# A change to a kernel

A Trainium2 kernel in raw Bass. Each change is traced through the code before it is run; then its result is given, and at the end why.

## The inputs

From the reference program:

~~~python
D_MODEL = 1024
BATCH = 1
SEQ = 512
DEPTH = 1
MIX_WIDTH = D_MODEL
ATTN_WIDTH = MIX_WIDTH // 2
SSM_WIDTH = MIX_WIDTH - ATTN_WIDTH
HEAD_DIM = 64
N_HEADS = ATTN_WIDTH // HEAD_DIM
DILATED_BRANCHES = ((128, 1), (512, 4), (2048, 16))
BLOCK = 128
SSM_GROUP = 16
N_SSM_GROUPS = SSM_WIDTH // SSM_GROUP
STATE_DIM = 64
D_FF = 2816
IN_WIDTH = 3 * ATTN_WIDTH + SSM_WIDTH
NORM_EPS = 1e-6
DT_MIN = 1e-3
DT_MAX = 1e-1
DEPTH_2 = 2
D_MIX = D_MODEL
D_POOL = D_MIX // 2
D_HGRN = D_MIX - D_POOL
POOL_WINDOWS = (2, 4, 8, 16)
N_POOL_GROUPS = len(POOL_WINDOWS)
POOL_GROUP_DIM = D_POOL // N_POOL_GROUPS
HGRN_HEADS = 4
HGRN_HEAD_DIM = D_HGRN // HGRN_HEADS
CHUNK = 64
D_IN = D_POOL + 4 * D_HGRN
D_FF_2 = ((8 * D_MODEL // 3 + 127) // 128) * 128
ALPHA = (2.0 * DEPTH_2) ** 0.25
BETA = (8.0 * DEPTH_2) ** -0.25
LN_EPS = 1e-5
RMS_EPS = 1e-6
_drawn_inputs = setup_inputs
def setup_inputs(seed=0):
    out = dict(first_inputs(seed))
    for name, value in second_inputs(seed + 1).items():
        if name != "x":
            out[name + "_2"] = value
    return out
def setup_inputs(seed=0):
    import zlib
    import numpy as np
    out = dict(_drawn_inputs(seed))
    spreads = {}
    factors = {'a_re': 64.0,
     'b_glu': 8.0,
     'ffn2_post_g': 3.235,
     'pool_scale_2': 8.0,
     'hgrn_norm_g_2': 24.543,
     'b_re': 2.845,
     'b_im': 2.882,
     'c_re': 2.846,
     'c_im': 2.725}
    for name, (base, spread) in spreads.items():
        noise = np.random.default_rng([zlib.crc32(name.encode()), seed]).standard_normal(out[name].shape)
        drawn = base * np.exp(spread * noise) if base else spread * noise
        out[name] = __import__('jax').numpy.asarray(drawn.astype(out[name].dtype))
    for name, factor in factors.items():
        out[name] = (out[name] * factor).astype(out[name].dtype)
    return out
~~~

## The kernel

This version passes the check below. Parts that the changes do not touch are left out, as marked.

~~~python
import math
import concourse.bass as bass
from concourse import mybir
P = 128
T = 512
D = 1024
KD = D // P
NF = 2816 // P
F32 = mybir.dt.float32
F32R = mybir.dt.float32r
U8 = mybir.dt.uint8
ALU = mybir.AluOpType
ACT = mybir.ActivationFunctionType
AX_X = mybir.AxisListType.X
MUL, ADD, SUB = ALU.mult, ALU.add, ALU.subtract
ALPHA = 4.0 ** 0.25
# ... lines 17 to 22 stand in the diff
TURN = 3
LEVELS = (0, 1, 2, 4, 8, 16, 32, 64)
COLS = {}
_at = 0
for _name, _n in (("ident", 128), ("g_f1pre", 8), ("g_f1post", 8), ("g_mpre", 8), ("g_mpost", 8),
                  ("g_f2pre", 8), ("g_f2post", 8), ("ln_g", 48), ("ln_b", 48), ("pool_scale", 8),
                  ("lb", 8), ("hg", 2), ("b_glu", 4), ("a_re", 16), ("a_im", 16), ("log_dt", 16),
# ... lines 30 to 41 left out
for _name, _n in (("f1", FFN_TILES), ("f1 out", OUT_TILES), ("m1", MIX1), ("m1 out", MIX1_OUT), ("f2", FFN_TILES),
# ... lines 43 to 46 left out
                  ("b1", FFN_TILES), ("b1 out", OUT_TILES)):
# ... lines 48 to 50 left out
def stream_plan():
# ... lines 52 to 60 left out
    def rows(name, nk, nn):
# ... lines 62 to 84 left out
    def then_inc(self, *a):
        return self
# ... lines 87 to 90 left out
class Steps:
# ... lines 92 to 98 left out
    def sem(self, name):
        if name not in self.sems:
            self.sems[name] = self.nc.alloc_semaphore(name)
        return self.sems[name]
    def done(self, name, *keys, empties=()):
        n = self.count[name] = self.count.get(name, 0) + 1
        if self.counting:
            for key in keys:
                assert key not in self.value, key
                self.value[key] = (name, n)
            for use in empties:
                self.emptied.setdefault(use, []).append((name, n))
        return self.sem(name), 1
    def at(self, key):
        if self.counting:
            return None, 0
        name, n = self.value[key]
        return self.sem(name), n
    def latest(self, name):
        return self.sem(name), self.count.get(name, 0)
    def empty(self, use):
        if self.counting or use is None:
            return []
        return [(self.sem(name), n) for name, n in self.emptied[use]]
class Banks:
# ... lines 124 to 126 left out
        self.before = {}
        self.held = set()
        self.turn = 0
    def take(self, use, hold=False):
        if use in self.of:
            return
        while self.turn % 8 in self.held:
            self.turn += 1
        i = self.turn % 8
        self.turn += 1
        self.of[use], self.before[use], self.had[i] = i, self.had[i], use
        if hold:
            self.held.add(i)
    def let_go(self, use):
        self.held.discard(self.of[use])
def build(nc, x_d, w_d, cst_d, s5_d, att_d, msk_d, out_d):
    n_units = w_d.shape[0]
    S = Steps(nc)
    B = Banks()
    top = [1152]
    def at(name, shape, dt, offset=None):
        size = math.prod(shape[1:]) * (1 if dt == U8 else 4)
        if offset is None:
            offset = top[0]
            top[0] += (size + 31) // 32 * 32
        return nc.alloc_sbuf_tensor_at(name, list(shape), dt, offset=offset)
# ... lines 153 to 163 left out
    whi = at("whi", [P, NS, 1024], F32R)
    o_w = top[0]
    wraw = at("wraw", [P, NS, 1024], F32)
    wlo = at("wlo", [P, NS, 1024], F32R, o_w)
# ... lines 168 to 177 left out
    Rb = at("Rb", [P, T], F32)
# ... lines 179 to 184 left out
    colf = at("colf", [P, 6, 4], F32)
# ... lines 186 to 205 left out
    Y, _ = ar("Y", [P, KD, T], F32)
# ... lines 207 to 210 left out
    PT, _ = ar("PT", [P, 4, T], F32)
# ... lines 212 to 217 left out
    XS, _ = ar("XS", [P, 64, 2, 16], F32)
# ... lines 219 to 228 left out
    FT, _ = ar("FT", [P, 4, T], F32)
    TT, _ = ar("TT", [P, 4 * T], F32)
# ... lines 231 to 235 left out
    PA, _ = ar("PA", [P, 2, 16 + T], F32)
# ... lines 237 to 240 left out
    def bank(use):
        return bank_t[B.of.get(use, 0)]
    def c(name, i=None, n=1):
        a, b = COLS[name]
        return cst[:, a:b] if i is None else cst[:, a + i:a + i + n]
    ident = c("ident")
    def f32(ap):
        return ap.bitcast(F32)
    landed = [S.sem(f"weights{i}") for i in range(NS)]
# ... lines 250 to 255 stand in the diff
    score = tmp[0:4] + [acc, sq]
    NEXT = {"f1": "m1", "m1": "f2", "f2": "a0", "a0": "h0", "h0": "b0", "b0": "a1", "a1": "h1", "h1": "b1"}
    def tensor_program(pe):
# ... lines 259 to 265 stand in the diff
            h = u % NS
            return whi[:, h, t * P:(t + n) * P], wlo[:, h, t * P:(t + n) * P], ends
        def open_bank(use, hold=False):
            B.take(use, hold) if S.counting else None
            for sem, n in S.empty(B.before[use]):
                pe.wait_ge(sem, n)
            return bank(use)
        def signal(ins, keys):
            if keys:
                ins.then_inc(*S.done("matmul", *keys))
        def mm3(b, sh, sl, mh, ml, start, stop, keys):
            pe.matmul(b, sh, mh, start=start, stop=False)
            pe.matmul(b, sl, mh, start=False, stop=False)
            signal(pe.matmul(b, sh, ml, start=False, stop=stop), keys)
        def gemm_group(use, fresh, keys=(), mid=None, idle=0, moving=(Hh, Hl), keep=False):
            mh, ml = moving
            B.take((use, 0), True), B.take((use, 1), True), B.take((use, 2), True), B.take((use, 3), True)
            bs = [bank((use, i)) for i in range(4)]
            tiles = [None] * 4
            keep_on(open_bank((use, 0)), idle)
            for i in range(4):
                hi, lo, ends = tiles[i] = tile()
                if fresh and i == 0:
                    pe.wait_ge(*S.at(("Hh", fresh, 0)))
                if i:
                    open_bank((use, i))
                pe.matmul(bs[i][:, :], hi, mh[:, 0, :], start=True, stop=False)
                pe.matmul(bs[i][:, :], lo, mh[:, 0, :], start=False, stop=False)
            if fresh:
                pe.wait_ge(*S.at(("Hl", fresh, 0)))
            for i in range(4):
                hi, lo, ends = tiles[i]
# ... lines 298 to 300 left out
            for k in range(1, KD):
                last = k == KD - 1
                if fresh and k < FIRST:
                    pe.wait_ge(*S.at(("Hh", fresh, k)))
                    for i in range(4):
                        hi, lo, ends = tiles[i] = tile()
# ... lines 307 to 309 left out
                    for i in range(4):
                        hi, lo, ends = tiles[i]
                        signal(pe.matmul(bs[i][:, :], hi, ml[:, k, :], start=False, stop=False), ends)
                else:
# ... lines 314 to 316 left out
                    for i in range(4):
                        hi, lo, ends = tile()
# ... lines 319 to 325 left out
        def gemm_tokens(use, toks, fresh, mid, idle=0, moving=(Hh, Hl)):
# ... lines 327 to 330 left out
            for k in range(KD):
                hi, lo, ends = tile(4)
                last = k == KD - 1
# ... lines 334 to 348 left out
        def row(use, nk, mh, ml, hk, lk, fresh, keys=(), mid=None):
            b = open_bank(use, True)
            for k in range(nk):
                hi, lo, ends = tile()
# ... lines 353 to 360 left out
        def half_rows(st, hk, lk, mid=None):
            mh, ml = hi_lo.get(st, (Hh, Hl))
            for nb in range(4):
                b = open_bank((st, "row", nb), True)
                for k in range(4):
                    hi, lo, ends = tile()
# ... lines 367 to 372 left out
        def rest_rows(st, hk, lk, mid=None):
            mh, ml = hi_lo.get(st, (Hh, Hl))
            for nb in range(4):
                b = bank((st, "row", nb))
                for k in range(4, 8):
                    hi, lo, ends = tile()
# ... lines 379 to 391 left out
        def keep_on(b, n):
            for _ in range(n):
                pe.matmul(b[:, :], identr[:, :], identr[:, :].unsqueeze(1).to_broadcast([P, 4, P]), start=True,
                          stop=True, skip_group_check=True)
        def col_sums(src, b, first, keys, perm=False):
# ... lines 397 to 402 left out
        def spread(slot, use, made, idle=0):
            b = open_bank(use)
            keep_on(b, idle)
            pe.wait_ge(*S.at(made))
            for m in range(4):
                ins = pe.matmul(b[:, m * P:(m + 1) * P], colf[:, slot, m:m + 1].to_broadcast([P, P]), ident, start=True,
                                stop=True, skip_group_check=True)
            signal(ins, (("full", use),))
        def rms_cols(tag, perm=False):
            b = open_bank((tag, "cols"))
            for name, src in (("acc", acc), ("sq", sq)):
                pe.wait_ge(*S.at((name, tag)))
                for p_ in range(2 if perm else 1):
                    last = name == "sq" and p_ == (1 if perm else 0)
                    col_sums(src[:, :], b, name == "acc" and not p_, (("full", (tag, "cols")),) if last else (), p_ == 1)
        def rms_mid(st, perm=False):
            def mid(k):
                if k == KD - 2:
                    rms_cols(st, perm)
                if k == KD - 1:
                    spread(0, (st, "rms"), ("spread", st))
# ... lines 424 to 428 left out
        def bank_squares(st, k):
            if 0 < k < KD - 1 and S.counting:
                B.take((st, "square", k))
        def out_rms(st, rows):
            for nb in rows:
                bank_squares(st, nb)
            post_norm(st)
        def post_norm(st):
            rms_cols((st, "post"))
            spread(0, (st, "post rms"), ("spread", (st, "post")), 3)
            B.take((st, "x", 0)), B.take((st, "x", 1))
        def ffn_out_rows(st, mid=None):
# ... lines 441 to 443 left out
                yield nb
        def out_ln(st, nk, rows):
            for nb in rows(ln_mid(st, nk)):
                late = nk == KD
                if nb == 3 + late:
                    for k in range(4 + late):
# ... lines 450 to 456 stand in the diff
            col_sums(sq[:, :], bank((st, "sum zz")), False, (("full", (st, "sum zz")),))
            spread(1, (st, "mean"), ("spread", (st, "mean")))
# ... lines 459 to 464 stand in the diff
                    b = open_bank((st, "centre"))
                    pe.wait_ge(*S.at(("z", st, 1)))
                    col_sums(zsum[:, :], b, True, (("full", (st, "centre")),))
                if (nb, k) == ((3, nk // 2 + 1) if nk > KD else (3, 7)):
                    spread(0, (st, "mu"), ("spread", (st, "mu")))
                if nb == 7 and k == nk - 2:
                    for name, src, ready in (("sum z", zsum, ("z", st, 6)), ("sum zz", acc, ("acc", st))):
                        b = open_bank((st, name), True)
                        pe.wait_ge(*S.at(ready))
                        col_sums(src[:, :], b, True, ())
            return mid
        def mixer_1():
            rms = rms_mid("m1", True)
            gemm_tokens("u", lambda h, k, m: h[:, k, m::4], "m1", rms, 9, (Mh, Ml))
            def turn_u(q):
                b = open_bank(("turn u", q))
                for s in range(4):
                    g = 8 * q + 2 * s
                    ins = pe.transpose(b[:, s * P:(s + 1) * P], U2[:, g:g + 2, :, :], ident)
                signal(ins, (("full", ("turn u", q)),))
# ... lines 485 to 529 left out
            def values(d):
# ... lines 531 to 536 left out
                for sb in range(tb + 1):
                    for e in range(2):
                        h = 2 * hp + e
                        ins = pe.matmul(b[64 * e:64 * e + 64, tb * P:(tb + 1) * P], Vt[:, sb, 64 * h:64 * h + 64],
                                        PT[:, (2 * d + e) % 4, sb * P:(sb + 1) * P], start=tb == 0, stop=sb == tb,
                                        skip_group_check=True)
# ... lines 543 to 600 left out
        def mixer_2(st):
# ... lines 602 to 616 left out
            def level(li):
                for h in range(4):
# ... lines 619 to 627 left out
                    for m in range(4):
                        s = slice(m * P, (m + 1) * P)
                        ins = pe.matmul(b[:, s], KS[:, h, s], QP[:, h, s], start=True, stop=True,
                                        skip_group_check=True)
                    signal(ins, (("full", use),))
            def far(n):
                for h in range(4):
# ... lines 635 to 639 left out
                    for a in range(2):
                        if n == P:
                            s, d = slice(2 * a * P, (2 * a + 1) * P), slice((2 * a + 1) * P, (2 * a + 2) * P)
                            ins = pe.matmul(b[:, a * P:(a + 1) * P], KS[:, h, s], QP[:, h, d], start=True, stop=True,
                                            skip_group_check=True)
# ... lines 645 to 692 left out
            for g in range(4):
                b = open_bank((st, "pool", g))
                hi, lo, ends = tile()
# ... lines 696 to 732 left out
    def scalar_program(act):
        next_hi = [0]
# ... lines 735 to 737 left out
        def hi(u):
            next_hi[0] = u + 1
            act.wait_ge(landed[u % NS], 16 * (u // NS + 1))
            act.activation(whi[:, u % NS, :], wraw[:, u % NS, :], ACT.Copy).then_inc(*S.done("weights_hi", ("hi", u)))
        def table(func):
            act.activation(epsc[:, 3:4], epsc[:, 0:1], func)
        def split_hi(st, k, src, scale=1.0):
# ... lines 745 to 767 left out
        def rms_mid(st, k, n=4):
# ... lines 769 to 785 left out
        def ffn(st, rms, arena_free, side=None, tmp_free=()):
            for j in range(0, NF, 2):
# ... lines 788 to 813 left out
                for i in range(2):
                    act.wait_ge(*S.at(("product", st, j + i)))
                    act.activation(Ah[:, j + i, :], tmp[2 + i][:, :], ACT.Copy).then_inc(
# ... lines 817 to 819 left out
        def square(st, k, src):
            for sem, n in S.empty(B.before.get((st, "square", k))):
                act.wait_ge(sem, n)
            act.activation(bank((st, "square", k))[:, :], src, ACT.Square).then_inc(
                *S.done("squares", ("square", st, k)))
        def out_rms(st, nk, ends, y_free, before):
            for nb in range(KD):
# ... lines 827 to 833 left out
                if nb == KD - 1:
                    table(ACT.Sqrt)
                    act.wait_ge(*S.at(("full", (before, "cols"))))
# ... lines 837 to 840 left out
                act.activation(Y[:, nb, :], row, ACT.Copy).then_inc(
                    *S.done("rows_out", ("Y", st, nb), empties=[(st, "row", nb)]))
                if nb < KD - 1:
                    act.wait_ge(*S.at(("Y", st, nb)))
                if nb == 0:
                    act.wait_ge(*S.at(("full", (before, "cols"))))
                    act.activation(acc[:, :], Y[:, nb, :], ACT.Square).then_inc(
# ... lines 848 to 850 left out
        def post_norm(st, then, g, small_free):
# ... lines 852 to 854 left out
            for k in range(KD):
# ... lines 856 to 862 left out
                if k == 4:
                    hi_to(START[then] + 8)
        def out_ln(st, nk, ends, then, li, acc_free, used):
            late = nk == KD
            for nb in range(KD):
                if nb == 3 + late:
# ... lines 869 to 873 left out
                    act.activation(MUb[:, :], bank((st, "mu"))[:, :], ACT.Copy).then_inc(
                        *S.done("scales", ("mu", st), empties=[(st, "mu")]))
# ... lines 876 to 878 left out
                if nb == 3 + late:
                    act.wait_ge(*S.at(("Y centred", st, 0)))
                    act.wait_ge(*S.at(acc_free))
                    act.activation(acc[:, :], Y[:, 0, :], ACT.Square).then_inc(*S.done("squares", ("acc 0", st)))
                    for k in range(1, 4):
                        act.wait_ge(*S.at(("Y centred", st, k)))
                        square(st, k, Y[:, k, :])
                if nb > 3:
                    act.wait_ge(*S.at(("Y", st, nb)))
                    if nb < KD - 1:
                        square(st, nb, Y[:, nb, :])
                    else:
                        act.activation(sq[:, :], Y[:, nb, :], ACT.Square).then_inc(*S.done("squares", ("sq", st)))
# ... lines 892 to 897 stand in the diff
            for k in range(KD):
                lg, lb_ = c("ln_g", li * 8 + k), c("ln_b", li * 8 + k)
                act.wait_ge(*S.at(("normed", st, k)))
                if then:
                    act.activation(Hh[:, k, :], Y[:, k, :], ACT.Identity, scale=lg, bias=lb_).then_inc(
                        *S.done("moving_hi", ("Hh", then, k)))
                act.activation(X[:, k, :], Y[:, k, :], ACT.Identity, scale=lg, bias=lb_).then_inc(
                    *S.done("rows_out", ("X", st, k)))
                if then and k == 4:
                    hi_to(START[then] + 8)
        def s5_small():
            yield
            def S_(i):
                return sp5[:, i, :]
            act.activation(S_(0), c("log_dt"), ACT.Exp).then_inc(*S.done("s5_act", "dt"))
            yield
            act.wait_ge(*S.at("dt a"))
            act.activation(S_(3), S_(1), ACT.Exp).then_inc(*S.done("s5_act", "magnitude"))
            yield
            yield
            act.wait_ge(*S.at("angle"))
            act.activation(S_(6), S_(5), ACT.Sin, scale=0.5).then_inc(*S.done("s5_act", "sine"))
            act.activation(S_(7), S_(5), ACT.Sin, scale=-0.5, bias=epsc[:, 2:3]).then_inc(*S.done("s5_act", "cosine"))
# ... lines 921 to 923 left out
            for g2 in range(2):
                for ri, src in enumerate((Bre, Bim)):
                    dst = B2.rearrange("p (a g n) -> p a g n", g=2, n=16)[64 * ri:64 * ri + 64, :, g2, :]
                    act.activation(dst, src[64 * g2:64 * g2 + 64, :, :], ACT.Copy).then_inc(
# ... lines 928 to 931 left out
        def turn_w(q):
            act.wait_ge(*S.at(("full", ("turn w", q))))
            for s in range(2):
                src = bank(("turn w", q))[:, s * 256:(s + 1) * 256].rearrange("p (r g q) -> p g r q", r=2, g=2)
                ins = act.activation(W1[:, 2 * q + s, :, :, :], src, ACT.Copy)
            ins.then_inc(*S.done("s5_act", ("W1 act", q), empties=[("turn w", q)]))
        def mixer_1():
# ... lines 939 to 946 left out
            for m in range(4):
                act.activation(U2[:, :, m, :], bank(("u", m))[:, :].rearrange("p (g n) -> p g n", n=16), ACT.Copy,
                               scale=rcol[:, 4 + m:5 + m]).then_inc(*S.done("s5_act", ("U2", m), empties=[("u", m)]))
            def turn_u(q):
                act.wait_ge(*S.at(("full", ("turn u", q))))
                for e in range(2):
                    src = bank(("turn u", q))[64 * e:64 * e + 64, :].rearrange("p (g j s) -> p g j s", g=4, s=2)
# ... lines 954 to 963 left out
            def lags(q):
                act.wait_ge(*S.at(("full", ("lags", q))))
                act.activation(Kr[:, 4 * q:4 * q + 4, :], bank(("lags", q))[:, :].rearrange("p (s n) -> p s n", s=4),
                               ACT.Copy).then_inc(*S.done("s5_act", ("Kr", q), empties=[("lags", q)]))
            for k in range(KD):
# ... lines 969 to 971 left out
                if k == KD - 1:
                    act.wait_ge(*S.at(("full", "v")))
                    for m in range(4):
                        act.activation(Vt[:, m, :], bank(("v", m))[:, :], ACT.Copy, scale=rcol[:, m:m + 1]).then_inc(
# ... lines 976 to 983 left out
            def attention():
                for d in range(-2, 16):
                    for u in (2 * d + 2, 2 * d + 3):
                        if 0 <= u < len(units):
# ... lines 988 to 991 left out
                            act.activation(s, s, ACT.Copy, scale=rcol[:, o + 2:o + 3]).then_inc(
# ... lines 993 to 1063 left out
        def mixer_2(l, st, arena_free, before):
# ... lines 1065 to 1078 left out
            for h in range(4):
                act.activation(QP[:, h, :], bank(((st, "q"), h))[:, :], ACT.Copy, scale=P ** -0.5).then_inc(
# ... lines 1081 to 1084 left out
            for m in range(4):
                act.activation(V2[:, m, :], bank(((st, "v"), m))[:, :], ACT.Copy).then_inc(
# ... lines 1087 to 1091 left out
            for g in range(4):
                act.activation(U3[:, g, 16:16 + T], bank(((st, "u"), g))[:, :], ACT.Copy).then_inc(
# ... lines 1094 to 1105 left out
            def outputs(h):
                use = (st, "outputs", h)
                act.wait_ge(*S.at(("full", use)))
                act.activation(Oh[:, h, :], bank(use)[:, :], ACT.Copy).then_inc(*S.done("rows_out", ("Oh raw", st, h)))
                act.wait_ge(*S.at(("full", (before, "sum zz") if h < 2 else (st, "head cols", h - 2))))
# ... lines 1111 to 1117 left out
            def pooled_split(g):
# ... lines 1119 to 1121 left out
                act.activation(Ph[:, g, :], tmp[g][:, :], ACT.Copy).then_inc(*S.done("moving_hi", ("Ph", st, g)))
# ... lines 1123 to 1157 left out
                split_hi(so, 4 + h, tmp[h][:, :])
                if h == 1:
                    hi_to(p + 4 + 7)
            hi_to(p + 4 + 15)
            ends = [p + 20 + 4 * (nb + 1) if nb < 4 else p + 36 + KD * (nb - 3) for nb in range(KD)]
            out_ln(so, KD, ends, NEXT[st], 3 * l + 1, ("full", (st, "head cols", 2)), None)
        def row_ends(st):
# ... lines 1165 to 1176 stand in the diff
                hi(2)
        side = s5_small()
        ffn("f1", True, (), side)
        out_rms("f1", NF, row_ends("f1"), ["masks kept"], "f1")
        post_norm("f1", "m1", "g_mpre", ("recip", "f1"))
        mixer_1()
        ffn("f2", True, (("H free", "m1o"),))
        out_rms("f2", NF, row_ends("f2"), [("post a", "m1o")], "f2")
        post_norm("f2", "a0", None, ("recip", "f2"))
        for l in range(2):
            a, h, b = f"a{l}", f"h{l}", f"b{l}"
            ffn(a, False, (("post a", "f2"), ("full", ("f2", "row", 7))) if l == 0 else
                (("X", "b0", 7), ("full", ("b0", "row", 7))), None, ("last product", "b0" if l else "f2"))
# ... lines 1190 to 1194 left out
    def vector_program(dve):
        next_lo = [0]
        slot_of = {}
        def lo_to(tile, late=False):
            while next_lo[0] <= min((tile - 4 if late else tile) // 8 + AHEAD, n_units - 1):
                lo(next_lo[0])
        def lo(u):
            next_lo[0] = u + 1
            if u in pool_lo:
                return
            dve.wait_ge(*S.at(("hi", u)))
            dve.tensor_tensor(wlo[:, u % NS, :], wraw[:, u % NS, :], f32(whi[:, u % NS, :]), SUB).then_inc(
                *S.done("weights_lo", ("lo", u)))
        def split_lo(st, k, src, scale=None, empties=()):
            mh, ml = hi_lo.get(st, (Hh, Hl))
            dve.wait_ge(*S.at(("Hh", st, k)))
            if scale is None:
                ins = dve.tensor_tensor(ml[:, k, :], src, f32(mh[:, k, :]), SUB)
            else:
                ins = dve.scalar_tensor_tensor(ml[:, k, :], src, scale, f32(mh[:, k, :]), MUL, SUB)
# ... lines 1215 to 1220 left out
        def rms_recip(tag, use, n=4):
# ... lines 1222 to 1224 left out
            if n > 4:
                dve.reciprocal(rcol[:, 0:n], small[:, 0:n]).then_inc(*S.done("columns", ("recip", tag)))
        def ffn(st, rms, arena_free, side=None):
            for j in range(0, NF, 2):
# ... lines 1229 to 1238 left out
                if rms:
                    if j == 0:
                        dve.wait_ge(*S.at(("Rb", st)))
                    for i in range(2):
                        if j:
                            dve.wait_ge(*S.at(("product", st, j - 2 + i)))
                        dve.tensor_tensor(tmp[i][:, :], gate[i], Rb[:, :], MUL).then_inc(
# ... lines 1246 to 1256 left out
                for i in range(2):
                    dve.wait_ge(*S.at(("Ah", st, j + i)))
                    dve.tensor_tensor(Al[:, j + i, :], tmp[2 + i][:, :], f32(Ah[:, j + i, :]), SUB).then_inc(
# ... lines 1260 to 1286 left out
        def post_norm(st, then, post_g, pre_g):
            rms_recip((st, "post"), (st, "post rms"))
            dve.wait_ge(*S.at(("full", (st, "post rms"))))
            dve.wait_ge(*S.at(("Y", st, KD - 1)))
            b = bank((st, "post rms"))
            for j in range(2):
                for sem, n in S.empty(B.before.get((st, "x", j))):
                    dve.wait_ge(sem, n)
# ... lines 1295 to 1298 left out
            for k in range(KD):
# ... lines 1300 to 1303 left out
                dve.tensor_tensor(bk[:, :], Y[:, k, :], b[:, :], MUL).then_inc(
# ... lines 1305 to 1317 left out
        def out_ln(st, nk, ends, then, xs, half, y_free, last):
            late = nk == KD
            for nb in range(KD):
# ... lines 1321 to 1342 left out
                dve.scalar_tensor_tensor(Y[:, nb, :], bank((st, "row", nb))[:, :], half, X[:, nb, :], MUL, ADD).then_inc(
                    *S.done("rows", ("Y", st, nb), empties=[(st, "row", nb)]))
                if aside:
                    lo_to(ends[nb] - 1)
                if nb == 3 + late:
                    dve.wait_ge(*S.at(("mu", st)))
                    dve.wait_ge(*S.at(("z", st, 3)))
                    for k in range(4):
                        dve.wait_ge(*S.at(("Y", st, k)))
                        dve.tensor_tensor(Y[:, k, :], Y[:, k, :], MUb[:, :], SUB).then_inc(
                            *S.done("rows", ("Y centred", st, k)))
# ... lines 1354 to 1359 left out
            dve.wait_ge(*S.at(("half col", st)))
            mean = column(1, (st, "mean"))
            dve.scalar_tensor_tensor(mean, z[:, 0:4 * WIDE:WIDE], 1.0 / D, rcol[:, 20:24], MUL, SUB).then_inc(
                *S.done("columns", ("spread", (st, "mean")), empties=[(st, "sum z")]))
            dve.wait_ge(*S.at(("spread", (st, "mean"))))
            dve.tensor_tensor(small[:, 4:8], mean, mean, MUL).then_inc(*S.done("columns", ("mean square", st)))
            dve.wait_ge(*S.at(("full", (st, "sum zz"))))
            dve.wait_ge(*S.at(("mean square", st)))
# ... lines 1368 to 1389 stand in the diff
                    split_lo(then, k - 1, X[:, k - 1, :])
                    if k == 5:
                        lo_to(START[then] + 8)
            if not last:
                dve.wait_ge(*S.at(("X", st, KD - 1)))
                split_lo(then, KD - 1, X[:, KD - 1, :])
        def then_(ins, *keys):
            ins.then_inc(*S.done("s5_dve", *keys))
        def s5_small():
# ... lines 1399 to 1414 left out
            dve.tensor_copy(msk[:, :, :].rearrange("p a b -> p (a b)"),
                            Y[:, 0:2, :].rearrange("p a b -> p (a b)")).then_inc(*S.done("rows", "masks kept"))
# ... lines 1417 to 1510 left out
        def turn_w(q):
            dve.wait_ge(*S.at(("full", ("turn w", q))))
            for s in range(2):
                src = bank(("turn w", q))[:, s * 256:(s + 1) * 256].rearrange("p (r g q) -> p g r q", r=2, g=2)
# ... lines 1515 to 1638 left out
        def mixer_2(l, st):
# ... lines 1640 to 1675 left out
            def level(li):
                if li == 6:
                    decays(7)
                for h in range(4):
# ... lines 1680 to 1683 left out
                    src = bank(use)[:, :].rearrange("p (i t) -> p i t", i=4)
# ... lines 1685 to 1699 left out
                    if h == 0:
                        dve.wait_ge(*S.at("masks kept"))
                    dve.copy_predicated(view, mk, src).then_inc(*S.done("decays", ("Sc", st, li, h), empties=[use]))
                if li != 6:
                    decays(li + 1)
            def pooled(g):
                w = 2 << g
                n = g + 1
                src = PA[:, (n - 1) % 2, :]
                dve.wait_ge(*S.at(("window", st, g)))
                dve.scalar_tensor_tensor(tmp[g][:, :], src[:, 16:16 + T], 1.0 / w, U3[:, g, 16:16 + T], MUL, SUB).then_inc(
                    *S.done("rows", ("pooled body", st, g)))
                dve.tensor_tensor(sq[:, 16 * g:16 * g + 16], src[:, 16:32], c("rcount", 16 * g, 16), MUL).then_inc(
                    *S.done("rows", ("window head", st, g)))
                dve.wait_ge(*S.at(("window head", st, g)))
                dve.tensor_tensor(tmp[g][:, 0:16], sq[:, 16 * g:16 * g + 16], U3[:, g, 16:32], SUB).then_inc(
                    *S.done("rows", ("pooled", st, g)))
            def pooled_split(g):
                dve.wait_ge(*S.at(("Ph", st, g)))
                dve.tensor_tensor(Pl[:, g, :], tmp[g][:, :], f32(Ph[:, g, :]), SUB).then_inc(
# ... lines 1720 to 1778 left out
                if h == 1:
                    lo_to(p + 4 + 7)
            lo_to(p + 4 + 15)
            ends = [p + 20 + 4 * (nb + 1) if nb < 4 else p + 36 + KD * (nb - 3) for nb in range(KD)]
            out_ln(so, KD, ends, NEXT[st], st, 1.0, [], False)
        def row_ends(st):
            return [START[st + " out"] + NF * (nb + 1) for nb in range(KD)]
# ... lines 1786 to 1794 stand in the diff
                lo(2)
            add_before("f1", k - 1)
        side = s5_small()
        ffn("f1", True, (), side)
        out_rms("f1", row_ends("f1"))
        dve.wait_ge(*S.at("half gains"))
        post_norm("f1", "m1", lambda k: gh[:, k:k + 1], "g_mpre")
# ... lines 1802 to 1812 left out
    def gpsimd_program(pool):
        def lo(u):
            if u in pool_lo:
                pool.wait_ge(*S.at(("hi", u)))
                pool.tensor_tensor(wlo[:, u % NS, :], wraw[:, u % NS, :], f32(whi[:, u % NS, :]), SUB).then_inc(
                    *S.done("weights_lo_pool", ("lo", u)))
        def gates(st):
            for j in range(NF):
                pool.wait_ge(*S.at(("silu", st, j)))
                pool.tensor_tensor(tmp[j % 2][:, :], tmp[j % 2][:, :], Rb[:, :], MUL).then_inc(
                    *S.done("pool_gates", ("gate", st, j)))
        def out_ln(st, xs, zsum_free):
            pool.wait_ge(*S.at(("Y", st, 1)))
            pool.wait_ge(*S.at(zsum_free))
            pool.tensor_tensor(zsum[:, :], Y[:, 0, :], Y[:, 1, :], ADD).then_inc(*S.done("pool_sums", ("z", st, 1)))
            for nb in range(2, 7):
                if nb == (3 if st != xs + "o" else 4):
                    pool.wait_ge(*S.at(("mu", st)))
                    pool.wait_ge(*S.at(("X scaled", xs, KD - 1)))
                    for k in range(4, KD):
                        pool.tensor_tensor(X[:, k, :], X[:, k, :], MUb[:, :], SUB).then_inc(
                            *S.done("pool_rows", ("X shifted", st, k)))
                pool.wait_ge(*S.at(("Y", st, nb)))
                pool.wait_ge(*S.at(("full", (st, "centre"))))
                pool.wait_ge(*S.at(("z", st, nb - 1)))
                pool.tensor_tensor(zsum[:, :], zsum[:, :], Y[:, nb, :], ADD).then_inc(*S.done("pool_sums", ("z", st, nb)))
# ... lines 1839 to 1842 left out
        def p(o, a, b, op, key):
            for pr in range(0, 16, 4):
                ins = pool.tensor_tensor(o[:, pr:pr + 4], a[:, pr:pr + 4], b[:, pr:pr + 4], op)
            ins.then_inc(*S.done("s5_pool", key))
            pool.wait_ge(*S.at(key))
        def s5_tables():
# ... lines 1849 to 1865 left out
            for ri, (re, im) in enumerate(((powers(0, 9), powers(1, 9)), (powers(2, 9), powers(0, 9)))):
                for n in range(4):
                    pr = 4 * n
                    ga, gt = Gs[:, n % 2, 0], Gs[:, n % 2, 1]
                    if n or ri:
                        pool.wait_ge(*S.at(("G2 part", ri, n - 1) if n else ("G2 part", ri - 1, 3)))
# ... lines 1872 to 1875 left out
                    for g2 in range(2):
                        r = slice(64 * g2, 64 * g2 + 64)
                        ins = pool.tensor_tensor(G2[64 * ri:64 * ri + 64, 2 * pr + g2:2 * pr + 8:2, :, :], ga[r], gt[r], SUB)
                    ins.then_inc(*S.done("s5_pool", ("G2 part", ri, n), *((("G2", ri),) if n == 3 else ())))
            pool.wait_ge(*S.at(("G2", 1)))
        def mixer_1():
# ... lines 1882 to 1892 left out
            for j in range(63):
# ... lines 1894 to 1898 left out
                pool.wait_ge(*S.at(("state half", j)))
# ... lines 1900 to 1907 left out
        def mixer_2(st, a):
# ... lines 1909 to 1912 left out
            for li in range(2, 10):
# ... lines 1914 to 1926 left out
                pool.tensor_tensor(k4[:, :, 0, :], k4[:, :, 0, :], Tm[:, :, 1:2].to_broadcast([P, nb, m]), MUL).then_inc(
# ... lines 1928 to 1932 left out
            for g in range(4):
                w = 2 << g
                src = U3[:, g, :]
# ... lines 1936 to 1938 left out
                for n in range(g + 1):
# ... lines 1940 to 1942 left out
                    pool.tensor_tensor(dst[:, 16:16 + T], src[:, 16:16 + T], src[:, 16 - d:16 - d + T], ADD).then_inc(
                        *S.done("pool_rows", *keys))
                    pool.wait_ge(*S.at(("window part", st, g, n)))
                    src = dst
# ... lines 1947 to 1952 left out
        lo(START["m1"] // 8 + AHEAD)
        mixer_1()
        lo(START["f2"] // 8 + AHEAD)
        gates("f2")
        lo(START["a0"] // 8 + AHEAD)
        for l in range(2):
            a, h, b = f"a{l}", f"h{l}", f"b{l}"
            out_ln(a, a, ("full", ("b0", "sum z")) if l else ("full", (("f2", "post"), "cols")))
            lo(START[h] // 8 + AHEAD)
            mixer_2(h, a)
            out_ln(h + "o", h, ("full", (h, "head cols", 3)))
            lo(START[b] // 8 + AHEAD)
            out_ln(b, b, ("full", (h + "o", "sum z")))
            if not l:
                lo(START["a1"] // 8 + AHEAD)
    def sync_program(sp):
        def load(u):
            if u >= NS:
                sp.wait_ge(*S.at(("unit", u - NS)))
            sp.dma_start(wraw[:, u % NS, :], w_d[u]).then_inc(landed[u % NS], 16)
        def distances(h):
            sp.dma_start(dist[h % 4][:, :], att_d[:, h, :]).then_inc(dist_in[h % 4], 16)
        def toeplitz(m0, m1):
            for m in range(m0, m1):
# ... lines 1977 to 1986 stand in the diff
                load(2)
        sp.dma_start(MUb[:, :], s5_d[:, 1, :]).then_inc(s5_in, 16)
        sp.dma_start(Y[:, 0:2, :], msk_d).then_inc(msk_in, 16)
        at_m1 = START["m1"] // 8 + NS
        for u in range(3, n_units):
            if u == 9:
                sp.dma_start(tmp[4][:, :], s5_d[:, 0, :]).then_inc(s5_in, 16)
            if u == at_m1 + 6:
                sp.wait_ge(*S.at(("recip", "m1")))
                distances(0)
            if u == at_m1 + 7:
                sp.wait_ge(*S.at(("G2", 1)))
                distances(1)
            if u == at_m1 + 8:
                sp.wait_ge(*S.at(("B2", 3)))
# ... lines 2002 to 2004 left out
            if u == at_m1 + 13:
                sp.wait_ge(*S.at("lags"))
                sp.wait_ge(*S.at("toeplitz zero"))
                toeplitz(0, 1)
            if u == at_m1 + 14:
                sp.wait_ge(*S.at(("score", 6)))
                distances(4)
                sp.wait_ge(*S.at(("score", 7)))
                distances(5)
                toeplitz(1, 8)
            if u == at_m1 + 16:
                sp.wait_ge(*S.at(("score", 14)))
                distances(6)
                sp.wait_ge(*S.at(("score", 15)))
                distances(7)
            load(u)
        for k in range(KD):
            sp.wait_ge(*S.at(("X", "b1", k)))
            sp.dma_start(out_d[:, k, :], X[:, k, :]).then_inc(stored, 16)
        sp.wait_ge(stored, 16 * KD)
# ... lines 2025 to 2027 left out
    S.counting = False
    S.count = {}
# ... lines 2030 to 2063 left out
def kernel(**inputs):
# ... lines 2065 to 2113 left out
    pos = np.arange(16)
# ... lines 2115 to 2130 left out
~~~

## The check

Each version is built for the chip and then run in the instruction-level simulator with its race detector on. The run must end, and the outputs must be finite and agree with the reference within bounds. A version can fail by a data race, a semaphore race, a deadlock, NaN or inf, wrong values, a read of memory that it has not written, or a refusal by the build. The simulator fills memory that was never written with NaN and refuses most reads of bytes that still belong to an earlier tile.

## Change 1, to the kernel above

~~~diff
--- before.py
+++ after.py
@@ -17,6 +17,7 @@
 NS = 4
 AHEAD = 2
 EARLY = 2
+LAST = 5
 HEADS = 8
 WIDE = 64
 FIRST = 4
@@ -250,6 +251,7 @@
     x_in = [S.sem(f"x{i}") for i in range(KD)]
     cst_in, s5_in, msk_in = S.sem("constants"), S.sem("s5"), S.sem("masks")
     dist_in = [S.sem(f"distances{i}") for i in range(4)]
+    first_in = S.sem("first half")
     skip_in, stored = S.sem("toeplitz"), S.sem("stored")
     pool_lo = {START[s] // 8 + AHEAD for s in ("m1", "f2", "a0", "h0", "b0", "a1", "h1", "b1") if START[s] % 8 == 0}
     units = [(2 * hp + e, tb) for hp in range(HEADS // 2) for tb in range(4) for e in range(2)]
@@ -259,7 +261,9 @@
         pos = [0]
         def tile(n=1):
             u, t = divmod(pos[0], 8)
-            if t == 0:
+            if pos[0] == 0:
+                pe.wait_ge(*S.at("first lo"))
+            if pos[0] == 4 or u and t == 0:
                 pe.wait_ge(*S.at(("lo", u)))
             pos[0] += n
             ends = (("unit", u),) if t + n == 8 else ()
@@ -450,7 +454,27 @@
                         bank_squares(st, k)
                 elif nb > 3:
                     bank_squares(st, nb)
-            keep_on(open_bank((st, "mean")), 4)
+            last = st == "b1"
+            if last:
+                for k in range(LAST, KD):
+                    B.take((st, "centred", k), True)
+            def centred(k, part):
+                b = bank((st, "centred", k))
+                if part == 0:
+                    for sem, n in S.empty(B.before[(st, "centred", k)]):
+                        pe.wait_ge(sem, n)
+                    pe.wait_ge(*S.at(("Y", st, k)))
+                    pe.matmul(b[:, :], ident, Y[:, k, :], start=True, stop=False, skip_group_check=True)
+                    return
+                if k == LAST:
+                    pe.wait_ge(*S.at(("negative", st)))
+                for m in range(4):
+                    ins = pe.matmul(b[:, m * P:(m + 1) * P], colf[:, 2, m:m + 1].to_broadcast([P, P]), ident, start=False,
+                                    stop=True, skip_group_check=True)
+                signal(ins, (("centred", st, k),))
+            keep_on(open_bank((st, "mean")), 0 if last else 4)
+            if last:
+                centred(LAST, 0)
             pe.wait_ge(*S.at(("Y", st, 7)))
             col_sums(Y[:, 7, :], bank((st, "sum z")), False, (("full", (st, "sum z")),))
             pe.wait_ge(*S.at(("sq", st)))
@@ -459,6 +483,11 @@
             spread(0, (st, "scale"), ("spread", (st, "scale")))
             B.let_go((st, "sum z"))
             B.let_go((st, "sum zz"))
+            if last:
+                centred(LAST, 1)
+                for k in range(LAST + 1, KD):
+                    centred(k, 0)
+                    centred(k, 1)
         def ln_mid(st, nk):
             def mid(k, nb):
                 if (nb, k) == ((2, nk // 2) if nk > KD else (3, 4)):
@@ -892,6 +921,10 @@
             act.wait_ge(*S.at(("variance", st)))
             act.activation(small[:, 12:16], small[:, 8:12], ACT.Sqrt, bias=epsc[:, 1:2]).then_inc(
                 *S.done("roots", ("root", st)))
+            if not then:
+                act.wait_ge(*S.at(("full", (st, "scale"))))
+                act.activation(Rb[:, :], bank((st, "scale"))[:, :], ACT.Copy).then_inc(
+                    *S.done("scales", ("scale kept", st)))
             if then:
                 hi_to(START[then])
                 act.wait_ge(*S.at(("H free", st)))
@@ -1165,12 +1198,17 @@
             return [START[st + " out"] + NF * (nb + 1) for nb in range(KD)]
         act.wait_ge(cst_in, 16)
         act.activation(identr[:, :], ident, ACT.Copy).then_inc(*S.done("scales", "identr"))
-        hi(0)
+        act.wait_ge(first_in, 16)
+        act.activation(whi[:, 0, 0:512], wraw[:, 0, 0:512], ACT.Copy).then_inc(*S.done("weights_hi", "first hi"))
         for k in range(KD):
             act.wait_ge(x_in[k], 16)
             pre_norm("f1", "g_f1pre", k, None)
             if k == 0:
                 act.wait_ge(*S.at("eps"))
+                act.wait_ge(landed[0], 16)
+                act.activation(whi[:, 0, 512:1024], wraw[:, 0, 512:1024], ACT.Copy).then_inc(
+                    *S.done("weights_hi", ("hi", 0)))
+                next_hi[0] = 1
             if k == 1:
                 hi(1)
             if k == 4:
@@ -1368,22 +1406,31 @@
             dve.scalar_tensor_tensor(small[:, 8:12], zz[:, 0:4 * WIDE:WIDE], 1.0 / D, small[:, 4:8], MUL, SUB).then_inc(
                 *S.done("columns", ("variance", st), empties=[(st, "sum zz")]))
             b1, b2 = bank((st, "mean")), bank((st, "scale"))
+            if last:
+                dve.tensor_scalar(colf[:, 2, :], mean, -1.0, None, MUL).then_inc(*S.done("columns", ("negative", st)))
             def centred(k):
                 dve.tensor_tensor(Y[:, k, :], Y[:, k, :], b1[:, :], SUB).then_inc(
-                    *S.done("rows", ("mean off", st, k), empties=[(st, "mean")] if k == KD - 1 else []))
+                    *S.done("rows", ("mean off", st, k),
+                            empties=[(st, "mean")] if k == (LAST if last else KD) - 1 else []))
             dve.wait_ge(*S.at(("root", st)))
             dve.reciprocal(column(0, (st, "scale")), small[:, 12:16]).then_inc(
                 *S.done("columns", ("spread", (st, "scale"))))
             dve.wait_ge(*S.at(("full", (st, "mean"))))
             dve.wait_ge(*S.at(("sq", st)))
-            for k in range(EARLY + last):
+            for k in range(LAST if last else EARLY):
                 centred(k)
             dve.wait_ge(*S.at(("full", (st, "scale"))))
             for k in range(KD):
-                if k >= EARLY + last:
+                if k >= EARLY and not last:
                     centred(k)
-                dve.wait_ge(*S.at(("mean off", st, k)))
-                dve.tensor_tensor(Y[:, k, :], Y[:, k, :], b2[:, :], MUL).then_inc(
+                if last and k >= LAST:
+                    dve.wait_ge(*S.at(("centred", st, k)))
+                    dve.wait_ge(*S.at(("scale kept", st)))
+                    src, by = bank((st, "centred", k))[:, :], Rb[:, :]
+                else:
+                    dve.wait_ge(*S.at(("mean off", st, k)))
+                    src, by = Y[:, k, :], b2[:, :]
+                dve.tensor_tensor(Y[:, k, :], src, by, MUL).then_inc(
                     *S.done("rows", ("normed", st, k), empties=[(st, "scale")] if k == KD - 1 else []))
                 if k and not last:
                     dve.wait_ge(*S.at(("X", st, k - 1)))
@@ -1786,9 +1833,16 @@
         dve.wait_ge(cst_in, 16)
         dve.tensor_scalar(gh[:, 0:8], c("g_f1post"), 0.5, None, MUL)
         dve.tensor_scalar(gh[:, 8:16], c("g_f2post"), 0.5, None, MUL).then_inc(*S.done("columns", "half gains"))
-        lo(0)
+        dve.wait_ge(*S.at("first hi"))
+        dve.tensor_tensor(wlo[:, 0, 0:512], wraw[:, 0, 0:512], f32(whi[:, 0, 0:512]), SUB).then_inc(
+            *S.done("weights_lo", "first lo"))
         for k in range(KD):
             split_lo("f1", k, X[:, k, :], c("g_f1pre", k))
+            if k == 0:
+                dve.wait_ge(*S.at(("hi", 0)))
+                dve.tensor_tensor(wlo[:, 0, 512:1024], wraw[:, 0, 512:1024], f32(whi[:, 0, 512:1024]), SUB).then_inc(
+                    *S.done("weights_lo", ("lo", 0)))
+                next_lo[0] = 1
             if k == 1:
                 lo(1)
             if k == 5:
@@ -1977,10 +2031,12 @@
                 for q in range(4):
                     sp.dma_start(W3[16 * m:16 * m + 16, 8 * q:8 * q + 8, 16 * m:P],
                                  Kr[32 * q:32 * q + 16, :, 0:P - 16 * m]).then_inc(skip_in, 16)
-        load(0)
+        sp.dma_start(wraw[:, 0, 0:512], w_d[0, :, 0:512]).then_inc(first_in, 16)
         sp.dma_start(cst[:, :], cst_d).then_inc(cst_in, 16)
         for k in range(KD):
             sp.dma_start(X[:, k, :], x_d[:, k, :]).then_inc(x_in[k], 16)
+            if k == 0:
+                sp.dma_start(wraw[:, 0, 512:1024], w_d[0, :, 512:1024]).then_inc(landed[0], 16)
             if k == 2:
                 load(1)
             if k == 5:
~~~

### Trace

1. Hunks in order.
- `LAST = 5`, and a new semaphore `first_in`.
- PE `tile()`: position 0 waits "first lo", position 4 waits ("lo",0), and later units wait at t == 0.
- PE `out_ln`, b1 only: three held banks ("centred", 5..7). Each takes `ident` × Y[k] plus a spread of `colf` slot 2. `keep_on` drops to 0.
- ACT `out_ln`, b1 only: copies the scale bank to `Rb`.
- ACT start: unit 0 converted in two halves.
- DVE `out_ln`: writes the negated mean to `colf[:, 2, :]`, centres only k 0..4, and takes k 5..7 from PSUM × `Rb`.
- DVE start: the low part of unit 0 in two halves.
- SP: unit 0 loaded by two DMAs.

2. Does the first half cover what PE reads? `whi[:, h, t * P:(t + n) * P]` with t = 0..3 reads columns 0..511. The f1 `gemm_group` calls `tile()` with n = 1, so positions 0..3 are the four k = 0 tiles. "first lo" comes after `dve.wait_ge(*S.at("first hi"))`, so both parts are ready. Position 4 is met exactly, since the step is 1, and it waits ("lo",0). Position 8 gives u = 1, t = 0 and waits ("lo",1). Every tile is covered.

3. `wlo` is placed at `o_w`, the same bytes as `wraw`. Does the in-place write meet the second DMA? DVE writes columns 0..511, while the DMA fills 512..1023: disjoint. ACT reads the second half after `act.wait_ge(landed[0], 16)`, and DVE overwrites it only after ("hi",0). The first half follows the same chain through `first_in` at 16.

4. Counts on `landed[0]`. The second-half DMA brings it to 16. `load(4)` waits ("unit",0), a PE signal downstream of ("lo",0), hence of landed 16. It then brings the semaphore to 32, and `hi(4)` waits 16 * (4 // 4 + 1) = 32. The two DMAs are never in flight together, so no wait can be met by mixed increments. `first_in` has one DMA only.

5. Start-up order. SP issues first half, constants, X0, second half without waits. ACT converts the first half, does `pre_norm` k = 0, waits "eps", then landed[0]. DVE does the low first half, then `split_lo` k = 0 (needs Hh 0, issued by ACT before its new wait), then ("hi",0). The writer of "eps" is not printed. The DVE loop shows nothing at k = 0 but the split, the new block and `add_before("f1", k - 1)`, which adds nothing there, so the new block cannot sit ahead of an "eps" inside that trip, and ("hi",0) is the only wait that would matter. `next_hi` and `next_lo` become 1 before unit 1 sets them to 2. On "weights_lo" the values are first lo 1, lo 0 2, lo 1 3, all increments from DVE in order.

6. Bank bookkeeping for b1. "sum z" and "sum zz" are held, and three more holds make five. Three banks remain for "mean" and "scale", which are successive takes and therefore distinct. Even a still-held row bank would leave two. The release of row banks lies in omitted lines. In the second pass `take` returns at once, so the mapping is stable.

7. Can a centred bank still be in use? Its predecessor is a row, square or earlier short use. `centred(k, 0)` waits on all of `S.empty(B.before[...])`. If it is a square of k ≤ 6, the sum of squares ("acc", st) was already awaited in `ln_mid` at nb == 7, so its reader does not depend on the new PE code. No cycle arises from that wait.

8. Arithmetic of the centred bank. `ident` as stationary gives ident.T @ Y[k] = Y[k] over 512 columns, one 2 KiB bank, start=True. The second set has out[i, j] = Σp colf[p, 2, m]·ident[p, j] = −mean of token 128m + j, with start=False. The has_written bits of all 512 columns were set by the first matmul, and no other start=True touches that held bank, so the value accumulates to Y − mean. Both operands are fp32, as in the existing `spread`. This equals the removed subtraction, up to rounding.

9. Is slot 2 of `colf` valid and free? DVE writes it after waiting ("spread",(st,"mean")), so its own input is complete. Any older reader of slot 2 is an earlier PE matmul; DVE has already passed ("full",(st,"sum zz")), a later matmul signal. PE reads it after ("negative", st) at k == LAST, and k = 6, 7 follow on the same queue. Slot 2 is within the six.

10. Writes over Y[5..7]. DVE writes "normed" after ("centred", st, k), signalled by a PE matmul following the one that read Y[k]; the Trainium skill's TensorE page states that matmuls complete in program order. Pool's zsum reads and ACT's squares feed the two sums, both complete by then. Y[7] is also read by `sq`, awaited explicitly. Nothing unordered remains there.

11. k 0..4: `centred(k)` runs before the scale wait, each result is awaited by ("mean off", st, k), and the mean bank is emptied at k = 4, its last use. For k = 5 the operands are PSUM and `Rb` in SBUF, one PSUM input only, which respects the skill's PSUM rule that a second PSUM tensor input reads as zeros.

12. `Rb`: earlier users include the f1/f2 gates of DVE and Pool, upstream of b1's scale signal that ACT awaits. DVE reads after ("scale kept", st). That read is ordered.

13. ACT reads the scale bank for the `Rb` copy while DVE reads `b2` for k = 0..4; both start on ("full",(st,"scale")), nothing orders them. Is that a conflict? The Trainium skill's PSUM page says two engines on one bank × quadrant collide on silicon, reads against reads included. No write is involved, so the values are not changed by ordering; whether the simulator's detector flags a read pair is not shown by the code. This stays the open risk.

14. Cycle at the tail. PE: scale spread needs DVE's reciprocal, which needs ACT's root, which needs the variance; none waits on the centred banks. "negative" is issued by DVE before the root wait. DVE at k = 5 waits on PE work placed after the scale spread, and on ACT's copy, placed before ACT's first "normed" wait. All resolve.

15. Weighing: halves, counts, banks, accumulation and signals close. The riskiest new access is the simultaneous read of the scale bank in step 13; among written data it is Y[5..7], closed by `dve.wait_ge(*S.at(("centred", st, k)))`. A pass is expected; if it fails, a PSUM conflict report on the scale bank is the likeliest form.

Verdict before the run: it passes the check (chance of passing: 84 in 100).

### Result

The version failed with a data race.

~~~text
PsumBankConflict: PSUM bank conflict (core 0): DVE READ(bank4) and the earlier Activation READ(bank4) both use PSUM bank 4, partitions 0-31, and nothing orders them: the earlier instruction is Activation instruction #1330 and engine DVE is only synchronized with Activation instructions through #1329.
Prior Instruction I-18894 : ACT Activation wait:S[matmul]>=819 out=[dt.float32@Rb_71_set:[[512, 128], [1, 512]]] in=[dt.float32@bank4_set:[[512, 128], [1, 512]], 0, 1, 0] func=ActivationFunctionType.Copy  update:S[scales]++1
Current Instruction I-22669 : DVE TensorTensor wait:S[rows]>=242 out=[dt.float32@Y_90_set:[[4096, 128], [1, 512]]] in=[dt.float32@Y_90_set:[[4096, 128], [1, 512]], dt.float32@bank4_set:[[512, 128], [1, 512]]] op=AluOpType.mult  update:S[rows]++1
~~~

## Trying a fix

Step 13 found this fault: Activation I-18894 copies bank4, the scale bank, into `Rb` while DVE I-22669 multiplies Y by that bank, and DVE is synchronized only through Activation #1329, not #1330. The repair tried here puts DVE's first `b2` read after ("scale kept", st).

~~~diff
--- before.py
+++ after.py
@@ -1421,4 +1421,6 @@
                 centred(k)
             dve.wait_ge(*S.at(("full", (st, "scale"))))
+            if last:
+                dve.wait_ge(*S.at(("scale kept", st)))
             for k in range(KD):
                 if k >= EARLY and not last:
@@ -1426,5 +1428,4 @@
                 if last and k >= LAST:
                     dve.wait_ge(*S.at(("centred", st, k)))
-                    dve.wait_ge(*S.at(("scale kept", st)))
                     src, by = bank((st, "centred", k))[:, :], Rb[:, :]
                 else:
~~~

The moved wait covers Activation's only read of the scale bank before any DVE read of it, and also the later reads of `Rb`. Activation's copy needs the root and PE's scale spread, neither of which needs the delayed multiplies, so no cycle arises. No count or space changes. The remaining risk is a fault hidden behind this one, in the held centred banks or their accumulation; those chains close by the printed waits, so a pass is likely. Chance of passing: 90 in 100.

The patched version passed the check.

The run confirms that the moved wait clears the bank conflict and that no fault hidden behind it shows; the patched version was not run on a chip. It cures the fault. It gives up the overlap of DVE's first product with ACT's copy, and keeps the rest of change 1. Letting all eight products read `Rb` after the same wait would do too. The try says that the chains of the centred banks close by the printed waits. The lines that read the squares and empty their banks are left out, so for those earlier users only the run bears this out.

## Why change 1 failed

The rule that decides the case is that two engines' accesses to one PSUM bank and quadrant need an order, two reads included. Both the message and the Trainium skill's PSUM page state it. Before the change the printed code gave b1's scale bank one reader, DVE, which waited for PE's signal.

A chip would be harmed if the reads overlap. One PE signal allows both, and nothing else keeps them apart. DVE first has its reciprocal and five subtractions to do, so the code does not show how often they would overlap.

The trace in hindsight. Step 13 found the exact pair, "nothing orders them", and cited the rule that reads against reads collide. It then went wrong: "No write is involved, so the values are not changed by ordering". The same skill page says colliding readers mostly get wrong data, so that sentence is false for silicon. It also left open whether the detector flags a read pair; the message shows that it does.

The printed code was enough. `("scale kept", st)` is waited for only under `if last and k >= LAST`, while `b2` is read for k 0 to 4 before it.

Step 15 then called the pair only the likeliest form of a failure and still forecast a pass. Step 12 ordered the `Rb` bytes and did not look at the bank that the copy reads. Step 14's "none waits on the centred banks" is also too strong: `centred(LAST, 0)`, with its waits for the emptied bank and for Y[5], stands in PE's queue before the last sums that the variance needs. No cycle came of it. The closings on the halves, semaphore counts, accumulation and centred banks are not contradicted by the runs, and the patched version keeps that code.

To carry over. When a change adds an access to a PSUM bank from a second engine (here ScalarE beside VectorE), look for an order between it and every access of the first engine to the same bank and quadrant, reads included. Two reads of one PSUM bank and quadrant by two engines that wait only for the same signal, with nothing ordering them, are a conflict, not a harmless sharing.
